# A change to a kernel

A Trainium2 kernel in Tile. Each change is traced through the code before it is run; then its result is given, and at the end why.

## The inputs

From the reference program:

~~~python
D_MODEL = 1024
BATCH = 1
SEQ = 2048
DEPTH = 1
D_MIX = D_MODEL
HG_WIDTH = D_MIX // 2
HG_HEAD_DIM = 128
HG_HEADS = HG_WIDTH // HG_HEAD_DIM
HG_CHUNK = 64
SW_WIDTH = D_MIX - HG_WIDTH
SW_HEAD_DIM = 64
SW_Q_HEADS = SW_WIDTH // SW_HEAD_DIM
SW_KV_HEADS = SW_Q_HEADS // 4
SW_KV_WIDTH = SW_KV_HEADS * SW_HEAD_DIM
WINDOW = 128
ROPE_THETA = 500000.0
ROPE_DIM = SW_HEAD_DIM // 4
DN_ALPHA = (2.0 * DEPTH) ** 0.25
DN_BETA = (8.0 * DEPTH) ** -0.25
LN_EPS = 1e-5
RMS_EPS = 1e-6
IN_SIZES = (HG_WIDTH, HG_WIDTH, HG_WIDTH, HG_WIDTH, SW_WIDTH, SW_KV_WIDTH, SW_KV_WIDTH, SW_WIDTH)
IN_WIDTH = sum(IN_SIZES)
IN_SPLITS = tuple(int(s) for s in np.cumsum(IN_SIZES)[:-1])
_first_inputs = first_inputs
_narrow_inputs = first_inputs
DEPTH_2 = 2
MIX_WIDTH = D_MODEL
BRANCH = MIX_WIDTH // 2
GLA_HEADS = 4
GLA_DK = BRANCH // 2 // GLA_HEADS
GLA_DV = BRANCH // GLA_HEADS
GLA_RANK = 16
GLA_TAU = 16.0
GLA_CHUNK = 64
SGU_GROUPS = 4
SGU_CHUNK = 128
RET_HEADS = 4
CHUNK = 64
def setup_inputs(seed=0):
    out = dict(first_inputs(seed))
    for name, value in second_inputs(seed + 1).items():
        if name != "x":
            out[name + "_2"] = value
    for name, value in third_inputs(seed + 2).items():
        if name != "x":
            out[name + "_3"] = value
    return out
def setup_inputs(seed=0):
    import zlib
    import numpy as np
    out = dict(_drawn_inputs(seed))
    spreads = {}
    factors = {'sinks': 2.676, 'l0_b_a_2': 3.179, 'l0_sgu_ln_b_2': 6.712, 'ml_b_i_3': 8.0}
    for name, (base, spread) in spreads.items():
        noise = np.random.default_rng([zlib.crc32(name.encode()), seed]).standard_normal(out[name].shape)
        drawn = base * np.exp(spread * noise) if base else spread * noise
        out[name] = __import__('jax').numpy.asarray(drawn.astype(out[name].dtype))
    for name, factor in factors.items():
        out[name] = (out[name] * factor).astype(out[name].dtype)
    return out
~~~

## The kernel

This version passes the check below. Parts that the changes do not touch are left out, as marked.

~~~python
from contextlib import ExitStack
import numpy as np
import concourse.bass as bass
import concourse.tile as tile
from concourse import mybir
from concourse._compat import with_exitstack
from concourse.masks import make_identity
F32 = mybir.dt.float32
F32R = mybir.dt.float32r
I32 = mybir.dt.int32
U8 = mybir.dt.uint8
BF16 = mybir.dt.bfloat16
AF = mybir.ActivationFunctionType
ALU = mybir.AluOpType
AX = mybir.AxisListType
PSUM = bass.MemoryType.PSUM
D = 1024
T = 2048
TB = 512
NB = T // TB
NEGB = -1e30
ALPHA1 = float(2.0 ** 0.25)
ALPHA2 = float(4.0 ** 0.25)
RS3 = float(0.375 ** 0.5)
def _r(a, b):
    return np.arange(a, b)
_RET_PERM = np.concatenate([_r(0, 16), _r(32, 48), _r(16, 32), _r(48, 64)])
def _retperm(base):
    return [np.concatenate([base + (2 * g + i) * 64 + _RET_PERM for i in range(2)]) for g in range(2)]
def _grp(base, n):
    return [_r(base + 128 * g, base + 128 * g + 128) for g in range(n)]
# ... lines 32 to 47 left out
def chunks_per_tile(n):
    return 8 if n == 128 else (4 if n == 256 else 2)
def pack_in(w, layer):
    w = np.asarray(w, dtype=np.float32)
    out = []
    for mode, cols in plan(layer):
        s = w[:, cols]
        n = len(cols)
        per = chunks_per_tile(n)
        s = s.reshape(8 // per, per, 128, n).transpose(0, 2, 1, 3).reshape(8 // per, 128, per * n)
        out.append(np.concatenate([s, np.zeros((8 // per, 128, 1024 - per * n), np.float32)], axis=2))
    return np.ascontiguousarray(np.concatenate(out, axis=0))
ORDER = {1: (4, 5, 6, 7, 0, 1, 2, 3), 2: (4, 5, 6, 7, 0, 1, 2, 3), 3: (4, 5, 6, 7, 0, 1, 2, 3), 4: (0, 1, 6, 7, 2, 3, 4, 5)}
def pack_out(w, layer):
    w = np.asarray(w, dtype=np.float32)
    w = w.reshape(8, 128, D)[list(ORDER[layer])]
    s = w.reshape(4, 2, 128, 2, 512).transpose(3, 0, 2, 1, 4).reshape(8, 128, 1024)
    return np.ascontiguousarray(s)
def _const_tables():
# ... lines 67 to 72 left out
    C = np.ones((128, T), f32)
    S = np.zeros((128, T), f32)
# ... lines 75 to 82 left out
    band = np.where((j > tq) & (j <= tq + 128), 0.0, NEGB).astype(f32)
# ... lines 84 to 109 left out
COLS = {}
# ... lines 111 to 116 left out
NCOL = _n
# ... lines 118 to 131 left out
    def put(name, a):
        o, w = COLS[name]
        a = np.asarray(a)
        cols[:a.shape[0], o:o + w] = a.reshape(a.shape[0], w)
# ... lines 136 to 175 left out
    bias = np.where(valid[:, None, :], g["att_rel_bias_3"][0][:, idx].transpose(1, 0, 2), np.float32(NEGB)).astype(f32)
# ... lines 177 to 185 left out
class Build:
    def __init__(self, ctx, tc, I, O, layers=(1, 2, 3, 4), nblk=NB):
        self.tc, self.nc, self.I, self.O = tc, tc.nc, I, O
        self.layers, self.nblk = layers, nblk
        pool = lambda name, bufs, **k: ctx.enter_context(tc.tile_pool(name=name, bufs=bufs, **k))
# ... lines 191 to 201 left out
    def const(self, shape, dt, name):
        return self.c1.tile(shape, dt, tag=name, name=name)
    def u(self, shape=(128, 512), dt=F32):
        return self.up.tile(list(shape), dt, tag="u", name="u")
    def t(self, shape=(128, 512), dt=F32):
        return self.tp.tile(list(shape), dt, tag="t", name="t")
    def g(self, shape=(128, 512)):
        return self.tp.tile(list(shape), F32, tag="g", name="g", bufs=2)
    def hp(self):
        return self.tc.high_priority(offset=2500)
    def later(self, n):
        return self.tc.high_priority(offset=-n)
    def tb(self):
        return self.tp.tile([128, 544], F32, tag="tb", name="tb", bufs=3)
    def pw(self):
        return self.tp.tile([128, 640], F32, tag="pw", name="pw", bufs=3)
    def big(self, i, shape, dt):
        return self.bp.tile(shape, dt, tag=f"big{i}", name="big")
    def s(self, n, tag):
        for w, bufs in ((8, 40), (16, 6), (24, 4), (32, 4), (64, 2)):
            if n <= w:
                return self.sp.tile([128, n], F32, tag=f"s{w}", name=tag, bufs=bufs)
    def acc(self):
        return self.ps_a.tile([128, 512], F32, tag="acc", name="acc")
    def mm(self):
        return self.ps_m.tile([128, 512], F32, tag="mm", name="mm")
    def col(self, name, i=0, n=1, p0=0, p1=128):
        o, w = COLS[name]
        return self.cols[p0:p1, o + i:o + i + n]
    def act(self, out, in_, f, scale=1.0, bias=0.0, accum=None):
        if isinstance(bias, float) and bias != 0.0:
            bias = self.cbias(bias)[:in_.shape[0]]
        if accum is None:
            return self.nc.scalar.activation(out, in_, f, bias=bias, scale=scale)
        return self.nc.scalar.activation(out, in_, f, bias=bias, scale=scale, accum_out=accum)
    def cbias(self, v):
        if v not in self.cb:
            t = self.const([128, 1], F32, f"cb{len(self.cb)}")
            self.nc.vector.memset(t, v)
            self.cb[v] = t
        return self.cb[v]
    def stt(self, out, in0, s, in1, op0, op1):
        return self.nc.vector.scalar_tensor_tensor(out, in0, s, in1, op0, op1)
    def tt(self, out, a, b, op, eng=None):
        return (eng or self.nc.vector).tensor_tensor(out, a, b, op)
    def ts(self, out, a, s1, s2, op0, op1=None, eng=None):
        eng = eng or self.nc.vector
        if op1 is None:
            return eng.tensor_scalar(out, a, s1, None, op0)
        return eng.tensor_scalar(out, a, s1, s2, op0, op1)
    def mmul(self, out, lhsT, rhs, start=True, stop=True):
        return self.nc.tensor.matmul(out, lhsT, rhs, start=start, stop=stop)
    def tr(self, out, in_):
        return self.nc.tensor.transpose(out, in_, self.ident)
    def rstd(self, y, v):
        q = self.s(v.shape[1], "nq")
        self.ts(y.bitcast(I32), v.bitcast(I32), -0.5, 1597463007.0, ALU.mult, ALU.add)
        self.stt(q, y, -0.5, y, ALU.mult, ALU.mult)
        self.tt(q, q, v, ALU.mult)
        self.stt(y, q, 1.5, y, ALU.add, ALU.mult)
        self.stt(q, y, RS3, y, ALU.mult, ALU.mult)
        self.tt(q, q, v, ALU.mult)
        self.stt(q, q, -1.25 / RS3, q, ALU.add, ALU.mult)
        self.stt(y, q, 1.875, y, ALU.add, ALU.mult)
# ... lines 266 to 297 left out
        self.kv = None
# ... lines 299 to 301 left out
        e0, e1, mx = self.s(4, "e0"), self.s(4, "e1"), self.s(4, "e2")
# ... lines 303 to 323 left out
        self.nsk = self.const([128, 8], F32, "nsk")
# ... lines 325 to 351 left out
    def weight(self, src, n=1024, eng=None):
        nc = self.nc
        with self.hp():
            st = self.wst.tile([128, n], F32, tag="wst", name="wst")
            nc.sync.dma_start(st, src[:, 0:n])
            hi = self.whl.tile([128, n], F32R, tag="whi", name="whi")
            lo = self.whl.tile([128, n], F32R, tag="wlo", name="wlo")
            nc.scalar.copy(hi, st)
            self.tt(lo, st, hi.bitcast(F32), ALU.subtract, eng)
        return hi, lo
    def next_w(self, n=1024, eng=None):
        w = self.weight(self.wi[self.wpos], n, eng)
        self.wpos += 1
        return w
    def group(self, ps, w, a, b):
        hi, lo = [x.rearrange("p (k c) -> p k c", k=8) for x in w]
        for k in range(8):
            self.mmul(ps[:, a:b], hi[:, k], self.ah[:, k, a:b], start=(k == 0), stop=False)
            self.mmul(ps[:, a:b], hi[:, k], self.al[:, k, a:b], start=False, stop=False)
            self.mmul(ps[:, a:b], lo[:, k], self.ah[:, k, a:b], start=False, stop=(k == 7))
    def in_b(self):
        ps = self.acc()
        self.group(ps, self.next_w(), 0, TB)
        return ps
    def in_b4(self):
        ps, ws = [], []
        for g in range(4):
            ps.append(self.acc())
            ws.append(self.next_w())
            self.group(ps[g], ws[g], 0, 256)
            if g < 2:
                self.flush()
        for g in range(4):
            self.group(ps[g], ws[g], 256, 512)
        self.flush()
        return ps
    def flush(self):
        if self.pending:
            self.pending.pop(0)()
    def in_a(self, n=512, hook=None):
        per = chunks_per_tile(n)
        acc = [self.acc() for _ in range(4)]
        for j in range(8 // per):
# ... lines 395 to 397 left out
            for t in range(4):
                c = slice(t * 128, t * 128 + 128)
                for i in range(per):
                    k = j * per + i
                    self.mmul(acc[t][:, 0:n], self.ah[:, k, c], hi[:, i], start=(k == 0), stop=False)
                    self.mmul(acc[t][:, 0:n], self.ah[:, k, c], lo[:, i], start=False, stop=False)
                    self.mmul(acc[t][:, 0:n], self.al[:, k, c], hi[:, i], start=False, stop=(k == 7))
            if hook:
                hook(j)
        return acc
    def gate(self, ps, out, half=0.5):
        with self.hp():
            self.act(out, ps, AF.Tanh, scale=half)
            self.stt(out, out, 1.0, ps, ALU.add, ALU.mult)
    def load_x(self, b):
        nc = self.nc
        for t in range(4):
            c = slice(t * 128, t * 128 + 128)
            for i in range(2):
                st = self.u()
                nc.sync.dma_start(st, self.I["xt"][b, t, :, i * 512:i * 512 + 512])
                h = self.ah[:, 4 * i:4 * i + 4, c]
                nc.scalar.copy(h, c4(st))
                self.tt(self.al[:, 4 * i:4 * i + 4, c], c4(st), h.bitcast(F32), ALU.subtract)
    def load_xr(self, b):
        self.xr = self.big(b % 2, [128, 4, D], F32)
        for t in range(4):
            self.nc.sync.dma_start(self.xr[:, t], self.I["xr"][b, t])
    def split_mix(self, p, views, scale):
        nc = self.nc
        ps = self.mm()
        for t in range(4):
            self.tr(ps[:, t * 128:t * 128 + 128], views[t])
        self.act(self.ah[:, p], ps, AF.Copy, scale=scale)
        self.stt(self.al[:, p], ps, scale, self.ah[:, p].bitcast(F32), ALU.mult, ALU.subtract)
    def split_ch(self, p, k):
        m = self.mix[:, (k - 4) * 1024 + 512:(k - 4) * 1024 + 1024]
        self.nc.scalar.copy(self.ah[:, p], m)
        self.tt(self.al[:, p], m, self.ah[:, p].bitcast(F32), ALU.subtract, self.nc.gpsimd)
    def mixv(self, t, k):
        return self.mix[:, t * 1024 + k * 128:t * 1024 + k * 128 + 128]
    def out_proj(self, layer, b, split):
# ... lines 440 to 443 left out
        if layer < 4:
            lng, lnb = [self.u() for _ in range(2)], [self.u() for _ in range(2)]
            for i in range(2):
                nc.sync.dma_start(lng[i], self.I["lnp"][2 * layer - 2:2 * layer - 1, i * 512:i * 512 + 512].partition_broadcast(128))
                nc.sync.dma_start(lnb[i], self.I["lnp"][2 * layer - 1:2 * layer, i * 512:i * 512 + 512].partition_broadcast(128))
        acc = [self.acc() for _ in range(4)]
        for j in range(4):
            hi, lo = self.weight(wo[j])
# ... lines 452 to 455 left out
            for i in range(2):
                for t in range(4):
                    self.out_mm(acc[t], t, 2 * j + i, hi[:, i], lo[:, i])
        sts = []
        for t in range(4):
            x = self.xr[:, t, 0:512]
            self.stt(x, x, alpha, acc[t], ALU.mult, ALU.add)
            if layer < 4:
                st = self.s(12, "bst")
                nc.vector.bn_stats(st[:, 0:6], x)
                sts.append(st)
        ws = []
        acc = [self.acc() for _ in range(4)]
        for j in range(4):
            hi, lo = self.weight(wo[4 + j])
            ws.append((hi.rearrange("p (k c) -> p k c", k=2), lo.rearrange("p (k c) -> p k c", k=2)))
            if j == 0:
                for i in range(2):
                    for t in range(4):
                        self.out_mm(acc[t], t, i, ws[0][0][:, i], ws[0][1][:, i])
        for t in range(4):
            for k in range(2, 8):
                hi, lo = ws[k // 2]
                self.out_mm(acc[t], t, k, hi[:, k % 2], lo[:, k % 2])
                if k == 4 and t > 1 and not last:
                    if t == 2:
# ... lines 482 to 484 left out
            x = self.xr[:, t, 512:1024]
            self.stt(x, x, alpha, acc[t], ALU.mult, ALU.add)
            if layer == 4:
                nc.sync.dma_start(self.O[b * TB + t * 128:b * TB + t * 128 + 128, :], self.xr[:, t])
# ... lines 489 to 495 left out
            if not last and t % 2 == 0:
                nm = self.s(1, "nm")
                self.stt(nm, mv[:, 0:1], -1.0, y, ALU.mult, ALU.mult)
                self.act(x, x, AF.Identity, scale=y, bias=nm)
                continue
            for i in range(2):
# ... lines 502 to 506 left out
        if not last:
            self.pending = [lambda: self.split_x(layer, 2, lng, lnb), lambda: self.split_done(layer, 3)]
            if layer == 3:
                self.pending.append(self.rms_row)
    def rms_row(self):
        ss = self.s(8, "ss8")
        for t in range(4):
            for i in range(2):
                sq = self.t()
                self.act(sq, self.xr[:, t, i * 512:i * 512 + 512], AF.Square, accum=ss[:, 4 * i + t:4 * i + t + 1])
        v = self.s(4, "v4")
        self.tt(v, ss[:, 0:4], ss[:, 4:8], ALU.add)
        self.ts(v, v, 1.0 / D, 1e-6, ALU.mult, ALU.add)
        self.rstd(self.rs[:, 0:4], v)
        self.rms_cols()
    def rms_cols(self):
        self.ts(self.rs[:, 4:8], self.rs[:, 0:4], 0.5, None, ALU.mult)
        self.tt(self.rs[:, 8:12], self.rs[:, 0:4], self.rs[:, 0:4], ALU.mult)
        ps = self.mm()
        for t in range(4):
            self.mmul(ps[:, t * 128:t * 128 + 128], self.rs[:, t:t + 1].to_broadcast([128, 128]), self.ident)
        self.RS = self.u()
        self.nc.scalar.copy(self.RS, ps)
# ... lines 530 to 543 left out
    def split_x(self, layer, t, lng, lnb):
        x = self.xr[:, t]
        c = slice(t * 128, t * 128 + 128)
        for j in range(2):
            ps = self.mm()
            for i in range(4):
                k = 4 * j + i
                self.tr(ps[:, i * 128:i * 128 + 128], x[:, k * 128:k * 128 + 128])
            f = self.t()
            for i in range(4):
                k = 8 * (layer - 1) + 4 * j + i
                o = slice(i * 128, i * 128 + 128)
                self.act(f[:, o], ps[:, o], AF.Identity, scale=self.lgn[:, k:k + 1], bias=self.lbn[:, k:k + 1])
            h = self.ah[:, 4 * j:4 * j + 4, c]
            self.nc.vector.tensor_copy(h, c4(f))
# ... lines 559 to 563 left out
    def split_done(self, layer, t):
        x = self.xr[:, t]
        c = slice(t * 128, t * 128 + 128)
        for j in range(2):
            ps = self.mm()
            for i in range(4):
                k = 4 * j + i
                self.tr(ps[:, i * 128:i * 128 + 128], x[:, k * 128:k * 128 + 128])
            h, l = self.ah[:, 4 * j:4 * j + 4, c], self.al[:, 4 * j:4 * j + 4, c]
            if layer < 3:
# ... lines 574 to 581 left out
    def out_mm(self, ps, t, k, hi, lo):
        c = slice(t * 128, t * 128 + 128)
        self.mmul(ps, self.ah[:, k, c], hi, start=(k == 0), stop=False)
        self.mmul(ps, self.ah[:, k, c], lo, start=False, stop=False)
        self.mmul(ps, self.al[:, k, c], hi, start=False, stop=(k == 7))
    def lconst(self, layer, b):
        n = {1: 1280, 2: 1792, 3: 1024, 4: 1920}[layer]
        t = self.lp.tile([128, 1920], F32, tag="lc", name="lc")
        src = self.I[f"lc{layer}"]
        if layer == 1:
            src = src[b]
        self.nc.sync.dma_start(t[:, 0:n], src)
        return t
# ... lines 595 to 603 left out
        self.act(eN, eP, AF.Exp, scale=-scale)
        self.act(eP, eP, AF.Exp, scale=scale)
        em = self.s(12, "em")
        self.act(em, sm, AF.Exp, scale=scale)
        return eP, eN, em
    def masked(self, ps):
        am = self.am[self.am_i]
        self.am_i ^= 1
        self.nc.vector.copy_predicated(c4(am), self.cmask.unsqueeze(1).to_broadcast([128, 4, 128]), c4(ps))
        return am
    def trans4(self, src):
        ps = self.mm()
        for t in range(4):
            self.tr(ps[:, t * 128:t * 128 + 128], src[:, t * 128:t * 128 + 128])
        out = self.t()
        self.nc.scalar.copy(out, ps)
        return out
    def rms_to_mix(self, ps, h, eps):
        ss = self.s(4, "ss")
        for t in range(4):
            self.act(self.mixv(t, h), ps[:, t * 128:t * 128 + 128], AF.Square, accum=ss[:, t:t + 1])
        v = self.s(4, "v4")
        self.ts(v, ss, 1.0 / 128, eps, ALU.mult, ALU.add)
        y = self.s(4, "y4")
        self.rstd(y, v)
        dst = self.mix.rearrange("p (t c) -> p t c", t=4)[:, :, h * 128:h * 128 + 128]
        self.tt(dst, c4(ps), y.unsqueeze(2).to_broadcast([128, 4, 128]), ALU.mult)
    def gate_mix(self, accs, c0, n=512, half=None):
        for t in range(4):
            g = self.g((128, n))
            self.gate(accs[t][:, 0:n], g, 0.5 if half is None else half[:, t:t + 1])
            m = self.mix[:, t * 1024 + c0:t * 1024 + c0 + n]
            self.tt(m, m, g, ALU.mult, self.nc.gpsimd)
    def v_from(self, accs, scale=None):
        with self.hp():
            for t in range(4):
                if scale is None:
                    self.nc.scalar.copy(self.vb[:, t, :, 0:128], c4(accs[t]))
                else:
                    self.act(self.vb[:, t, :, 0:128], c4(accs[t]), AF.Copy, scale=scale[:, t:t + 1])
    def rope1(self, ps, out, C, S):
        sh = self.t()
        with self.hp():
            self.nc.vector.stream_shuffle(sh, ps, [i + 8 if i < 8 else (i - 8 if i < 16 else i) for i in range(32)])
            self.tt(out, ps, C, ALU.mult)
        self.tt(sh, sh, S, ALU.mult)
        self.tt(out, out, sh, ALU.add)
    def layer1(self, b, lc):
        nc = self.nc
        C, S, band = lc[:, 0:512], lc[:, 512:1024], lc[:, 1024:1280]
        first = self.in_b4()
        kt = self.t()
        self.rope1(first[0], kt, C, S)
        xs = self.big(b % 2, [128, 8, TB], F32R)
        K = []
        for kv in range(2):
            kh, kl = xs[:, 2 * kv], xs[:, 2 * kv + 1]
            self.stack_k(kt, kv, kh, kl)
            K.append((kh, kl))
        if b > 0:
            kp = xs[:, 4:8, 384:512]
            for kv in range(2):
                self.stack_k(self.kpv, kv, kp[:, kv], kp[:, 2 + kv])
            K = [(kh, kl, kp[:, kv], kp[:, 2 + kv]) for kv, (kh, kl) in enumerate(K)]
        nc.gpsimd.tensor_copy(self.kpv, kt[:, 384:512])
        vc = self.t()
        with self.hp():
            nc.scalar.copy(vc, first[1])
        ps = self.mm()
        for t in range(4):
            self.tr(ps[:, t * 128:t * 128 + 128], vc[:, t * 128:t * 128 + 128])
        V = xs[:, 4:8, 0:384]
        self.stack_v(c4(ps), V)
        V = [V[:, t] for t in range(4)]
        if b > 0:
            vp = self.u(dt=F32R)[:, 0:384]
            self.stack_v(self.vpv.unsqueeze(1), vp.unsqueeze(1))
            V.append(vp)
        nc.vector.tensor_copy(self.vpv, ps[:, 384:512])
        swa = self.swa(b, 0, [self.stack_q(first[2 + g], C, S) for g in range(2)], K[0], V, band)
        sg = self.mix.rearrange("p (t c) -> p t c", t=4)[:, :, 0:512]
        fs = [sg[:, :, h * 128:h * 128 + 128] for h in range(4)]
        for h in range(4):
            ps = self.in_b()
            with self.hp():
                self.act(fs[h], c4(ps), AF.Sigmoid)
                self.ts(fs[h], fs[h], self.oml[:, h:h + 1], self.lb[:, h:h + 1], ALU.mult, ALU.add)
            if h:
                next(swa)
        qs = []
        for g in range(2):
            qs.append(self.stack_q(self.in_b(), C, S))
            next(swa)
        swa = self.swa(b, 1, qs, K[1], V, band)
        self.v_from(self.in_a(hook=lambda j: next(swa) if j else None))
        kds = []
        for h in range(4):
            kd = self.u()
            self.ts(c4(kd), fs[h], -1.0, 1.0, ALU.mult, ALU.add)
            kds.append(kd)
        self.act(sg, sg, AF.Ln)
        qs = []
        for h in range(4):
            s = self.u()
            self.gate(self.in_b(), s)
            qs.append(s)
            if h < 2:
                next(swa)
        self.load_xr(b)
        for h in range(4):
            self.hgrn_head(h, kds[h], fs[h], qs[h])
        for c in range(4):
            g = self.g()
            self.gate(self.in_b(), g)
            m = self.mix[:, c * 1024 + 512:c * 1024 + 1024]
            self.tt(m, m, g, ALU.mult, nc.gpsimd)
        def split(p):
            k = ORDER[1][p]
            if k < 4:
                self.split_mix(p, [self.mixv(t, k) for t in range(4)], self.half["hgw"][:, k:k + 1])
            else:
                self.split_ch(p, k)
        split, hook = self.early(split)
        self.gate_mix(self.in_a(hook=hook), 0)
        return split
    def early(self, split):
        done = set()
        def once(p):
            if p not in done:
                done.add(p)
                split(p)
        def hook(j):
            if j in (1, 2):
                once(2 * j - 2)
                once(2 * j - 1)
        return once, hook
    def stack_k(self, k, kv, kh, kl):
        src = k[64 * kv:64 * kv + 64]
        for r in (slice(0, 64), slice(64, 128)):
            self.nc.scalar.copy(kh[r], src)
        for r in (slice(0, 64), slice(64, 128)):
            self.tt(kl[r], src, kh[64 * kv:64 * kv + 64].bitcast(F32), ALU.subtract)
    def stack_v(self, src, V):
        for kv in range(2):
            v = V[:, :, 192 * kv:192 * kv + 192].rearrange("p t (w d) -> p t w d", w=3)
            x = src[:, :, 64 * kv:64 * kv + 64]
            self.act(v[:, :, 0:3:2], x.unsqueeze(2).to_broadcast([128, V.shape[1], 2, 64]), AF.Copy, scale=0.5)
            self.stt(v[:, :, 1], x, 0.5, v[:, :, 0].bitcast(F32), ALU.mult, ALU.subtract)
    def stack_q(self, ps, C, S):
        q = self.t()
        self.rope1(ps, q, C, S)
        out = []
        for i in range(2):
            r, o = slice(64 * i, 64 * i + 64), slice(64 - 64 * i, 128 - 64 * i)
            x = self.u(dt=F32R)
            self.nc.scalar.copy(x[r], q[r])
            self.tt(x[o], q[r], x[r].bitcast(F32), ALU.subtract)
            out.append((x, r))
        return out
    def swa(self, b, kv, qs, K, V, band):
        heads = qs[0] + qs[1]
        nxt = self.swa_scores(b, 0, kv, heads, K, band)
        yield
        for t in range(4):
            cur = nxt
            if t < 3:
                nxt = self.swa_scores(b, t + 1, kv, heads, K, band)
            self.swa_out(b, t, kv, cur, V)
            yield
    def swa_scores(self, b, t, kv, heads, K, band):
        nc = self.nc
        off = 128 if b == 0 and t == 0 else 0
        c = slice(t * 128, t * 128 + 128)
        nm, den = self.s(4, "nm"), self.s(4, "den")
        pm = []
        for i in range(2):
            ps = self.mm()
            p = self.t()
            for j in range(2):
                x, r = heads[2 * i + j]
                o = 256 * j
                parts = [(o, K[0][:, (t - 1) * 128:(t + 1) * 128], K[1][:, (t - 1) * 128:(t + 1) * 128])] if t else [(o + 128, K[0][:, 0:128], K[1][:, 0:128])]
                if t == 0 and b > 0:
                    parts.append((o, K[2], K[3]))
                for o1, kh, kl in parts:
                    dst = ps[:, o1:o1 + kh.shape[1]]
                    self.mmul(dst, x[:, c], kh, start=True, stop=False)
                    self.mmul(dst, x[r, c], kl[r], start=False, stop=True)
                h = 4 * kv + 2 * i + j
                nc.vector.tensor_tensor_reduce(out=p[:, o + off:o + 256], in0=ps[:, o + off:o + 256], in1=band[:, off:256], scale=-0.125,
                                               scalar=self.nsk[:, h:h + 1], op0=ALU.add, op1=ALU.min, accum_out=nm[:, 2 * i + j:2 * i + j + 1])
            pm.append(p)
        es = self.s(4, "es")
        self.tt(es, self.col("sinks", 4 * kv, 4), nm, ALU.add)
        self.act(es, es, AF.Exp)
        for j in range(4):
            o = 256 * (j % 2)
            p = pm[j // 2][:, o + off:o + 256]
            self.act(p, p, AF.Exp, scale=-1.0, bias=nm[:, j:j + 1], accum=den[:, j:j + 1])
        self.tt(den, den, es, ALU.add)
        nc.vector.reciprocal(den, den)
        for j in range(4):
            o = 256 * (j % 2)
            p = pm[j // 2][:, o + off:o + 256]
            self.act(p, p, AF.Copy, scale=den[:, j:j + 1])
        return pm
    def swa_out(self, b, t, kv, pm, V):
        nc = self.nc
        kks = [1] if b == 0 and t == 0 else [0, 1]
        pT = {}
        for kk in kks:
            ps = self.mm()
            for n, j in enumerate((0, 2, 1, 3)):
                o = 256 * (j % 2) + 128 * kk
                self.tr(ps[:, n * 128:n * 128 + 128], pm[j // 2][:, o:o + 128])
            hi, lo = self.u(dt=F32R), self.u(dt=F32R)
            nc.scalar.copy(hi, ps)
            self.tt(lo, ps, hi.bitcast(F32), ALU.subtract)
            pT[kk] = hi, lo
        ps = self.mm()
        for i in range(2):
            o = 256 * i
            for kk in kks:
                v = V[t if kk else t - 1][:, 192 * kv + 64 * i:192 * kv + 64 * i + 128]
                for n in range(2):
                    self.mmul(ps[:, o:o + 256], v, pT[kk][n][:, o:o + 256], start=(kk == kks[0] and n == 0), stop=(kk == 1 and n == 1))
        m = self.mix.rearrange("p (c w) -> p c w", c=4)[:, 2 * kv:2 * kv + 2, 512 + 128 * t:640 + 128 * t]
        for i in range(2):
            r, o = slice(64 * i, 64 * i + 64), slice(64 - 64 * i, 128 - 64 * i)
            pv = ps[:, 256 * i:256 * i + 256].rearrange("p (c w) -> p c w", c=2)
            nc.scalar.copy(m[r], pv[o])
            self.tt(m[r], m[r], pv[r], ALU.add)
    def hgrn_head(self, h, kd, lf, qs):
        nc = self.nc
        G = self.t()
        for t in range(4):
# ... lines 840 to 843 left out
        ps = self.mm()
# ... lines 845 to 858 left out
        S = self.S1[:, h]
# ... lines 860 to 879 left out
    def layer2(self, b, lc):
# ... lines 881 to 884 left out
        def proj(ps):
            x = self.u()
            with self.hp():
                nc.scalar.copy(x, ps)
            qk.append(x)
        for ps in self.in_b4():
            proj(ps)
        lrt = self.s(64, "lrt").rearrange("p (t r) -> p t r", t=4)
        for t, ps in enumerate(self.in_a(272)):
# ... lines 894 to 896 left out
        ps = self.mm()
        for t in range(4):
            self.tr(ps[0:16, t * 128:t * 128 + 128], lrt[:, t])
        alr = self.t((96, 512), F32R)
        wa = self.t((96, 256), F32R)
# ... lines 902 to 909 left out
        for g in range(2):
            ps = self.mm()
            self.mmul(ps, wa[:, g * 128:g * 128 + 128], alr)
            ba = self.col("b_a", g)
            self.act(x4[:, g], ps, AF.Abs, bias=ba)
            self.ts(x4[:, 2 + g], ps, ba, 0.0, ALU.add, ALU.min)
        self.act(x4[:, 0:2], x4[:, 0:2], AF.Exp, scale=-1.0)
        self.act(x4[:, 0:2], x4[:, 0:2], AF.Ln, bias=1.0)
        Gs = []
        for g in range(2):
            self.tt(x4[:, g], x4[:, 2 + g], x4[:, g], ALU.subtract)
            nc.vector.tensor_tensor_scan(x4[:, 2 + g], self.rst, x4[:, g], 0.0, ALU.mult, ALU.add)
            Gs.append(x4[:, 2 + g])
        ems = []
        for g in range(2):
            eP, eN, em = self.decays(Gs[g], 1.0 / 16)
            self.stt(qk[g], qk[g], 0.125, eP, ALU.mult, ALU.mult)
            self.tt(qk[2 + g], qk[2 + g], eN, ALU.mult, nc.gpsimd)
            ems.append(em)
        for t, ps in enumerate(self.in_a(256)):
            with self.hp():
# ... lines 931 to 934 left out
        for t, ps in enumerate(self.in_a()):
            s = self.u()
            with self.hp():
                self.act(s, ps, AF.Gelu_apprx_tanh)
            svs.append(s)
        us = []
        for t, ps in enumerate(self.in_a()):
            s = self.u()
            with self.hp():
                self.act(s, ps, AF.Gelu_apprx_tanh)
            us.append(s)
        sps = []
        mv, v, y = self.s(32, "mv32"), self.s(16, "v16"), self.s(16, "y16")
# ... lines 948 to 964 left out
        for t, ps in enumerate(self.in_a()):
# ... lines 966 to 976 left out
        def split(p):
            k = ORDER[2][p]
            sc = self.half["glag"][:, k:k + 1] if k < 4 else 0.5
            self.split_mix(p, [self.mixv(t, k) for t in range(4)], sc)
# ... lines 981 to 983 left out
    def pair_heads(self, g, qd, kd, S, em, finish, coef=None):
        ams = []
        for i in range(2):
            r = slice(64 * i, 64 * i + 64)
            ps = self.mm()
            for t in range(4):
                c = slice(t * 128, t * 128 + 128)
                self.mmul(ps[:, c], kd[r, c], qd[r, c])
            ams.append(self.masked(ps))
        kT = self.trans4(kd)
        inc = self.mm()
# ... lines 995 to 1014 left out
    def ret_tables(self, b):
# ... lines 1016 to 1027 left out
        for c in (c1, c2, c3):
            self.stt(ang, k, -c, ang, ALU.mult, ALU.add)
        self.ts(ang, ang, 3.1415925, -3.1415925, ALU.min, ALU.max)
        C, S = self.u(), self.u()
        self.act(C, ang, AF.Abs)
        self.act(C, C, AF.Sin, scale=-1.0, bias=float(np.pi / 2))
        self.act(S, ang, AF.Sin, scale=self.col("sgn"))
        return C, S
    def layer3(self, b, lc):
# ... lines 1037 to 1040 left out
        C, S = self.ret_tables(b)
        qk = []
        perm = [(i + 16) % 32 for i in range(32)]
        for i in range(4):
# ... lines 1045 to 1052 left out
            self.tt(c4(s), c4(s), gt[:, i // 2, i % 2].unsqueeze(1).to_broadcast([128, 4, 128]), ALU.mult)
            qk.append(s)
        self.v_from(self.in_a())
        for g in range(2):
            self.pair_heads(g, qk[g], qk[2 + g], self.S3[:, g], None, self.groupnorm_to_mix, coef=self.col("cg", g))
        pl = []
        for g in range(4):
# ... lines 1060 to 1066 left out
            for l in range(g + 1):
                d = 1 << l
                start = 16 - ((2 << g) - (2 << l))
                cur = self.tb()
                self.tt(cur[:, start:528], prev[:, start:528], prev[:, start - d:528 - d], ALU.add, nc.gpsimd if l == 0 else None)
                prev = cur
            w = 2 << g
            out = self.u()
            self.stt(out, prev[:, 16:528], 1.0 / w, pb[:, 16:528], ALU.mult, ALU.subtract)
            if b == 0:
                e = self.s(16, "e16")
                self.tt(e, prev[:, 16:32], self.col("cinv", 16 * g, 16), ALU.mult)
                self.tt(out[:, 0:16], e, pb[:, 16:32], ALU.subtract)
            pl.append(out)
        for g in range(4):
            gd = self.g()
# ... lines 1083 to 1086 left out
        def split(p):
            k = ORDER[3][p]
            if k < 4:
                self.split_mix(p, [self.mixv(t, k) for t in range(4)], self.half["retg"][:, k:k + 1])
            else:
                self.split_ch(p, k)
# ... lines 1093 to 1109 left out
    def layer4(self, b, lc):
# ... lines 1111 to 1141 left out
        for t, ps in enumerate(self.in_a(264)):
# ... lines 1143 to 1146 left out
        ps = self.mm()
        for t in range(4):
            self.tr(ps[0:36, t * 128:t * 128 + 128], self.ift[:, t])
        gps = ps
        xd = self.dp.tile([4, 128, D], F32, tag="xd", name="xd")
# ... lines 1152 to 1154 left out
        kv = self.kv = self.big(b % 2, [128, 8, TB], F32R)
# ... lines 1156 to 1158 left out
        for t, ps in enumerate(self.in_a()):
# ... lines 1160 to 1166 left out
            self.ts(sst, sst, rs2[:, t:t + 1], 64e-6, ALU.mult, ALU.add)
            qks.append(qk)
        def qk_out(j):
            if j != 1:
# ... lines 1171 to 1178 left out
            for g in range(4):
                ps2 = self.mm()
                for t in range(4):
                    self.tr(ps2[:, t * 128:t * 128 + 128], qks[t][:, g * 128:g * 128 + 128])
                for i in range(2):
                    r, o = slice(64 * i, 64 * i + 64), slice(64 - 64 * i, 128 - 64 * i)
# ... lines 1185 to 1193 left out
        for t, ps in enumerate(self.in_a(256, hook=qk_out)):
# ... lines 1195 to 1200 left out
        gt = self.ml_gates(gps)
        band = self.band(b, qh, ql, (old, kv), near, far)
        self.v_from(self.in_a(hook=lambda j: next(band)), rs)
        for h in range(4):
            q = self.conv4(h, self.in_b(), RS)
            next(band)
            k = self.conv4(4 + h, self.in_b(), RS)
            next(band)
            next(band)
            self.ml_head(h, q, k, gt)
        self.xr = self.big(1 - b % 2, [128, 4, D], F32)
# ... lines 1212 to 1225 left out
        for i2 in range(2):
            ps = self.mm()
            for t in (2 * i2, 2 * i2 + 1):
                for i in range(2):
                    o = (t % 2) * 256 + i * 128
                    self.tr(ps[:, o:o + 128], cv[i][:, t * 128:t * 128 + 128])
                st = self.s(6, "st6")
                lnp.append(ps[:, (t % 2) * 256:(t % 2) * 256 + 256])
                nc.vector.bn_stats(st, lnp[t])
                nc.vector.bn_aggr(mv[:, 2 * t:2 * t + 2], st)
# ... lines 1236 to 1248 left out
        for t in range(4):
            th = self.g() if t < 2 else self.t()
            with self.hp():
                self.act(th, accs[t], AF.Tanh, scale=hrs[:, t:t + 1])
            ths.append(th)
        ss = self.s(16, "ss16")
        for t in range(4):
# ... lines 1256 to 1266 left out
        def split(p):
            k = ORDER[4][p]
            if k < 2:
                m = self.bandv(k)
                nc.scalar.copy(halves(self.ah[:, p]), m)
                self.tt(halves(self.al[:, p]), m, halves(self.ah[:, p].bitcast(F32)), ALU.subtract, nc.gpsimd)
            else:
                self.split_mix(p, [self.mixv(t, k) for t in range(4)], self.half["mlg"][:, k - 2:k - 1] if k < 6 else 0.25)
        split, hook = self.early(split)
        self.gate_mix(self.in_a(hook=hook), 256, half=hrs)
        return split
    def bandv(self, c):
        return self.mix.rearrange("p (t w) -> p t w", t=4)[:, 2 * c:2 * c + 2, 0:256]
    def band(self, b, qh, ql, kv, near, far):
        units = [(h, tp) for h in range(4) for tp in range(2)]
        nxt = self.band_scores(b, *units[0], qh, ql, kv, near, far)
        for i, (h, tp) in enumerate(units):
            cur = nxt
            if i + 1 < len(units):
                nxt = self.band_scores(b, *units[i + 1], qh, ql, kv, near, far)
            yield
            self.band_out(b, h, tp, cur, kv)
            yield
    def band_scores(self, b, h, tp, qh, ql, kv, near, far):
        nc = self.nc
        r = slice(64 * (h % 2), 64 * (h % 2) + 64)
        shared = None
        probs = []
        for i in range(2):
            t = 2 * tp + i
            c = slice(t * 128, t * 128 + 128)
            w0 = max(0, 4 - t) * 128 if b == 0 else 0
            n0 = max(w0, 384)
            p = self.pw()
            m = self.s(3, "m3")
            mx = 3e38
            parts = [(n0, 640, near[:, h, n0 - 384:256], m[:, 0:1])]
            if w0 < 384:
                parts.append((w0, 384, far[:, w0:384], m[:, 1:2]))
            for a, e, bias, acc in parts:
                k0, k1 = t + a // 128, t + e // 128
                if k0 < 4 < k1:
                    left, right = max(4 - k0, 2), max(k1 - 4, 2)
                    ps = self.mm()
                    runs = [(0, 0, 4 - left, left), (left * 128, 1, 0, right)]
                    o = (left - (4 - k0)) * 128
                else:
                    if a >= 384:
                        shared = shared or (self.mm(), [0])
                        ps, o = shared[0], shared[1][0]
                        shared[1][0] += 256
                    else:
                        ps, o = self.mm(), 0
                    runs = [(o, k0 // 4, k0 % 4, k1 - k0)]
                for at, side, k, n in runs:
                    key = kv[side][:, h, k * 128:(k + n) * 128]
                    dst = ps[:, at:at + n * 128]
                    self.mmul(dst, qh[h][:, c], key, start=True, stop=False)
                    self.mmul(dst, ql[h // 2][r, c], key[r], start=False, stop=True)
                nc.vector.tensor_tensor_reduce(out=p[:, a:e], in0=ps[:, o:o + e - a], in1=bias, scale=-1.0, scalar=mx, op0=ALU.add, op1=ALU.min, accum_out=acc)
                mx = acc
            d = m[:, 2:3]
            self.act(p[:, w0:640], p[:, w0:640], AF.Exp, scale=-1.0, bias=mx, accum=d)
            nc.vector.reciprocal(d, d)
            self.act(p[:, w0:640], p[:, w0:640], AF.Copy, scale=d)
            probs.append(p)
        return probs
    def band_out(self, b, h, tp, probs, kv):
        nc = self.nc
        t0 = 2 * tp
        lo = 4 if b == 0 else t0 + 1
        both = list(range(lo, t0 + 5))
        one = ([] if b == 0 else [(t0, 0)]) + [(t0 + 5, 1)]
        val = lambda k: kv[k // 4][:, 4 + k % 4, h * 128:h * 128 + 128]
        blk = lambda k, i: probs[i][:, (k - t0 - i) * 128:(k - t0 - i) * 128 + 128]
        def turned(blocks):
            ps = self.mm()
            for n, (k, i) in enumerate(blocks):
                self.tr(ps[:, n * 128:n * 128 + 128], blk(k, i))
            return ps[:, 0:128 * len(blocks)]
        full = []
        for a in range(0, len(both), 2):
            ks = both[a:a + 2]
            ps = turned([(k, i) for k in ks for i in range(2)])
            hi, lw = [self.t((128, ps.shape[1]), F32R) for _ in range(2)]
            nc.scalar.copy(hi, ps)
            self.tt(lw, ps, hi.bitcast(F32), ALU.subtract)
            full += [(val(k), x[:, n * 256:n * 256 + 256]) for n, k in enumerate(ks) for x in (hi, lw)]
            if a == 0:
                ps = turned(one)
                e = self.t((128, ps.shape[1]))
                nc.scalar.copy(e, ps)
        o = self.mm()
        for n, (v, x) in enumerate(full):
            self.mmul(o[:, 0:256], v, x, start=(n == 0), stop=(n == len(full) - 1))
            if n == 0:
                for j, (k, i) in enumerate(one):
                    self.mmul(o[:, i * 128:i * 128 + 128], val(k).bitcast(F32), e[:, j * 128:j * 128 + 128], start=False, stop=False)
        r, q = slice(64 * (h % 2), 64 * (h % 2) + 64), slice(64 - 64 * (h % 2), 128 - 64 * (h % 2))
        m = self.mix[:, (2 * (h // 2) + tp) * 1024:(2 * (h // 2) + tp) * 1024 + 256]
        nc.scalar.copy(m[r], o[q, 0:256])
        self.tt(m[r], m[r], o[r, 0:256], ALU.add)
# ... lines 1369 to 1381 left out
        self.act(th, o, AF.Tanh, scale=0.5)
        self.stt(o, th, 1.0, o, ALU.add, ALU.mult)
        return o
    def ml_gates(self, ps):
        nc = self.nc
        ip, lf, az = self.t((4, 512)), self.t((4, 512)), self.t((4, 512))
        bi, bf = self.col("bif", 0, 1, 0, 4), self.col("bif", 0, 1, 32, 36)
        self.act(ip, ps[0:4], AF.Identity, bias=bi)
        self.act(az, ps[32:36], AF.Abs, bias=bf)
        self.ts(lf, ps[32:36], bf, 0.0, ALU.add, ALU.min)
        self.act(az, az, AF.Exp, scale=-1.0)
        self.act(az, az, AF.Ln, bias=1.0)
        self.tt(lf, lf, az, ALU.subtract)
        bc, m = self.t((4, 512)), self.t((4, 512))
# ... lines 1396 to 1401 left out
        R = self.t()
        nc.gpsimd.memset(R, 0.0)
        bcast = lambda a: a.unsqueeze(2).to_broadcast([4, 4, 128])
        M = az
# ... lines 1406 to 1423 left out
        ps = self.mm()
# ... lines 1425 to 1427 left out
        ps = self.mm()
        for t in range(4):
            self.tr(ps[:, t * 128:t * 128 + 128], R[:, t * 128:t * 128 + 128])
        tok = self.s(64, "tok")
        nc.vector.tensor_copy(tok.rearrange("p (t k h) -> p t k h", t=4, k=4), ps.rearrange("p (t k w) -> p t k w", t=4, k=4)[:, :, :, 0:4])
# ... lines 1433 to 1435 left out
    def ml_head(self, h, q, k, gt):
# ... lines 1437 to 1439 left out
        ps = self.mm()
        self.mmul(ps, self.sel[:, h:h + 1].to_broadcast([64, 128]), nM)
        D = self.t()
        self.tt(c4(D), c4(ps), self.amask.unsqueeze(1).to_broadcast([128, 4, 128]), ALU.add)
        for t in range(4):
            c = slice(t * 128, t * 128 + 128)
            self.act(D[:, c], D[:, c], AF.Exp, bias=tok[:, t, 0, h:h + 1])
        ps = self.mm()
        for t in range(4):
# ... lines 1449 to 1451 left out
        ps = self.mm()
        for t in range(4):
            self.tr(ps[:, t * 128:t * 128 + 128], k[:, t * 128:t * 128 + 128])
        kw = self.t()
        self.stt(c4(kw), c4(ps), 2.0 * kc, tok[:, :, 2, h:h + 1].to_broadcast([128, 4, 128]), ALU.mult, ALU.mult)
# ... lines 1457 to 1482 left out
    def run(self):
        self.setup()
        for b in range(self.nblk):
            self.load_x(b)
            if 1 not in self.layers:
                self.load_xr(b)
            for l in self.layers:
                self.wi = self.I[f"wi{l}"]
                self.wpos = 0
                lc = self.lconst(l, b)
                split = {1: self.layer1, 2: self.layer2, 3: self.layer3, 4: self.layer4}[l](b, lc)
                self.out_proj(l, b, split)
def halves(ap):
    return ap.rearrange("p (a b) -> p a b", a=2)
def c4(ap):
    return ap.rearrange("p (a b) -> p a b", a=4)
@with_exitstack
def tile_kernel(ctx: ExitStack, tc: tile.TileContext, I, O, layers=(1, 2, 3, 4), nblk=NB):
    Build(ctx, tc, I, O, layers, nblk).run()
def kernel(**inputs):
# ... lines 1503 to 1506 left out
    feeds, I = {}, {}
    for name, a in arrays.items():
        feeds[f"in_{name}_dram"] = a
        I[name] = nc.dram_tensor(f"in_{name}_dram", a.shape, mybir.dt.from_np(a.dtype), kind="ExternalInput").ap()
    O = nc.dram_tensor("out_0_dram", (T, D), F32, kind="ExternalOutput").ap()
# ... lines 1512 to 1516 left out
~~~

## The check

Each version is built for the chip and then run in the instruction-level simulator with its race detector on. The run must end, and the outputs must be finite and agree with the reference within bounds. A version can fail by a data race, a semaphore race, a deadlock, NaN or inf, wrong values, a read of memory that it has not written, or a refusal by the build. The simulator fills memory that was never written with NaN and refuses most reads of bytes that still belong to an earlier tile. Tile gives a tile its slot at its first write; tiles of one tag take their slots in the order in which the code first writes them, while other ready work may be reordered; a deadlock over slots is found when the kernel is built.

## Change 1, to the kernel above

~~~diff
--- before.py
+++ after.py
@@ -688,8 +688,7 @@
             with self.hp():
                 self.act(fs[h], c4(ps), AF.Sigmoid)
                 self.ts(fs[h], fs[h], self.oml[:, h:h + 1], self.lb[:, h:h + 1], ALU.mult, ALU.add)
-            if h:
-                next(swa)
+            next(swa)
         qs = []
         for g in range(2):
             qs.append(self.stack_q(self.in_b(), C, S))
@@ -707,7 +706,7 @@
             s = self.u()
             self.gate(self.in_b(), s)
             qs.append(s)
-            if h < 2:
+            if h < 3:
                 next(swa)
         self.load_xr(b)
         for h in range(4):
@@ -762,13 +761,12 @@
         return out
     def swa(self, b, kv, qs, K, V, band):
         heads = qs[0] + qs[1]
-        nxt = self.swa_scores(b, 0, kv, heads, K, band)
-        yield
-        for t in range(4):
-            cur = nxt
-            if t < 3:
-                nxt = self.swa_scores(b, t + 1, kv, heads, K, band)
-            self.swa_out(b, t, kv, cur, V)
+        p = []
+        for t in range(6):
+            if t < 4:
+                p.append(self.swa_scores(b, t, kv, heads, K, band))
+            if t > 1:
+                self.swa_out(b, t - 2, kv, p[t - 2], V)
             yield
     def swa_scores(self, b, t, kv, heads, K, band):
         nc = self.nc
@@ -778,9 +776,9 @@
         pm = []
         for i in range(2):
             ps = self.mm()
-            p = self.t()
+            p = self.t() if i else self.pw()
             for j in range(2):
-                x, r = heads[2 * i + j]
+                x, r = heads[i + 2 * j]
                 o = 256 * j
                 parts = [(o, K[0][:, (t - 1) * 128:(t + 1) * 128], K[1][:, (t - 1) * 128:(t + 1) * 128])] if t else [(o + 128, K[0][:, 0:128], K[1][:, 0:128])]
                 if t == 0 and b > 0:
@@ -789,22 +787,24 @@
                     dst = ps[:, o1:o1 + kh.shape[1]]
                     self.mmul(dst, x[:, c], kh, start=True, stop=False)
                     self.mmul(dst, x[r, c], kl[r], start=False, stop=True)
-                h = 4 * kv + 2 * i + j
+            for j in range(2):
+                o = 256 * j
+                h = 4 * kv + i + 2 * j
                 nc.vector.tensor_tensor_reduce(out=p[:, o + off:o + 256], in0=ps[:, o + off:o + 256], in1=band[:, off:256], scale=-0.125,
-                                               scalar=self.nsk[:, h:h + 1], op0=ALU.add, op1=ALU.min, accum_out=nm[:, 2 * i + j:2 * i + j + 1])
+                                               scalar=self.nsk[:, h:h + 1], op0=ALU.add, op1=ALU.min, accum_out=nm[:, i + 2 * j:i + 2 * j + 1])
             pm.append(p)
         es = self.s(4, "es")
         self.tt(es, self.col("sinks", 4 * kv, 4), nm, ALU.add)
         self.act(es, es, AF.Exp)
         for j in range(4):
-            o = 256 * (j % 2)
-            p = pm[j // 2][:, o + off:o + 256]
+            o = 256 * (j // 2)
+            p = pm[j % 2][:, o + off:o + 256]
             self.act(p, p, AF.Exp, scale=-1.0, bias=nm[:, j:j + 1], accum=den[:, j:j + 1])
         self.tt(den, den, es, ALU.add)
         nc.vector.reciprocal(den, den)
         for j in range(4):
-            o = 256 * (j % 2)
-            p = pm[j // 2][:, o + off:o + 256]
+            o = 256 * (j // 2)
+            p = pm[j % 2][:, o + off:o + 256]
             self.act(p, p, AF.Copy, scale=den[:, j:j + 1])
         return pm
     def swa_out(self, b, t, kv, pm, V):
@@ -814,8 +814,8 @@
         for kk in kks:
             ps = self.mm()
             for n, j in enumerate((0, 2, 1, 3)):
-                o = 256 * (j % 2) + 128 * kk
-                self.tr(ps[:, n * 128:n * 128 + 128], pm[j // 2][:, o:o + 128])
+                o = 256 * (j // 2) + 128 * kk
+                self.tr(ps[:, n * 128:n * 128 + 128], pm[j % 2][:, o:o + 128])
             hi, lo = self.u(dt=F32R), self.u(dt=F32R)
             nc.scalar.copy(hi, ps)
             self.tt(lo, ps, hi.bitcast(F32), ALU.subtract)
@@ -1291,7 +1291,7 @@
         nc = self.nc
         r = slice(64 * (h % 2), 64 * (h % 2) + 64)
         shared = None
-        probs = []
+        probs, todo = [], []
         for i in range(2):
             t = 2 * tp + i
             c = slice(t * 128, t * 128 + 128)
@@ -1299,7 +1299,6 @@
             n0 = max(w0, 384)
             p = self.pw()
             m = self.s(3, "m3")
-            mx = 3e38
             parts = [(n0, 640, near[:, h, n0 - 384:256], m[:, 0:1])]
             if w0 < 384:
                 parts.append((w0, 384, far[:, w0:384], m[:, 1:2]))
@@ -1323,14 +1322,17 @@
                     dst = ps[:, at:at + n * 128]
                     self.mmul(dst, qh[h][:, c], key, start=True, stop=False)
                     self.mmul(dst, ql[h // 2][r, c], key[r], start=False, stop=True)
-                nc.vector.tensor_tensor_reduce(out=p[:, a:e], in0=ps[:, o:o + e - a], in1=bias, scale=-1.0, scalar=mx, op0=ALU.add, op1=ALU.min, accum_out=acc)
-                mx = acc
-            d = m[:, 2:3]
+                todo.append((p, m, a, e, ps[:, o:o + e - a], bias, acc))
+            probs.append((p, m, w0))
+        for p, m, a, e, ps, bias, acc in todo:
+            mx = 3e38 if a >= 384 else m[:, 0:1]
+            nc.vector.tensor_tensor_reduce(out=p[:, a:e], in0=ps, in1=bias, scale=-1.0, scalar=mx, op0=ALU.add, op1=ALU.min, accum_out=acc)
+        for p, m, w0 in probs:
+            d, mx = m[:, 2:3], m[:, 1:2] if w0 < 384 else m[:, 0:1]
             self.act(p[:, w0:640], p[:, w0:640], AF.Exp, scale=-1.0, bias=mx, accum=d)
             nc.vector.reciprocal(d, d)
             self.act(p[:, w0:640], p[:, w0:640], AF.Copy, scale=d)
-            probs.append(p)
-        return probs
+        return [p for p, m, w0 in probs]
     def band_out(self, b, h, tp, probs, kv):
         nc = self.nc
         t0 = 2 * tp
~~~

### Trace

1. Hunks in diff order.
- layer1, head loop: `next(swa)` is now called for every h.
- layer1, gate loop: `if h < 2` becomes `if h < 3`.
- `swa`: a six-trip loop with list `p`; output lags scores by two. Touches tags "t", "pw", "mm", "u".
- `swa_scores`: `p` is `self.pw()` for i=0 and `self.t()` for i=1. Heads pair as i, i+2, and the matmuls of both heads precede the reduces. The indices of `h`, `nm`, `pm` change.
- `swa_out`: the transpose source indices change.
- `band_scores`: reduces are deferred through `todo`, then come Exp, reciprocal and scaling per entry of `probs`. Touches the shared "mm" bank, "pw" and `m` columns.

2. Does any `next` run past the end? `swa` yields once for each t in 0..5, so six times. First generator: h=0,1,2,3 give four and `for g in range(2)` gives two, six in all. Second: `hook=lambda j: next(swa) if j else None` runs with n=512, so `chunks_per_tile` is 2 and j is 0..3, giving three; h=0,1,2 give three more. Six again: no StopIteration, and no part of a generator is left unrun. The old count was five and five against `1 + 4` yields.

3. Pipeline by hand.
- t=0: scores 0. t=1: scores 1. t=2: scores 2, out 0.
- t=3: scores 3, out 1. t=4: out 2. t=5: out 3.

`p[t - 2]` always exists when read, so every window tile is written out once.

4. Are three "pw" slots enough in `swa`? Scores 0, 1 and 2 take slots 1, 2 and 3. Scores 3 writes a fourth tile, which needs slot 1; its last readers are out 0's transposes, earlier in code. Those need "mm" and "u" tiles that also precede scores 3. The first pw tile of the second generator is the fifth and needs the slot of p[1], read by out 1 of the first generator. No cycle. The tile is [128, 640] and columns 0:512 are used, so it fits.

5. Tag "t" in `swa`. Before, each scores call held two t tiles and two calls overlapped: four. Now each holds one and three overlap: three. Between calls two are held, as before. `stack_q` adds `q` and `sh` between calls, both last read inside it. Demand does not grow.

6. Tag "u". The bufs are set in left-out `__init__`. In the first generator the query tiles `x` now finish at h=3, one stage sooner. In the second generator, the order after the `kds` is s0, out 1, s1, out 2, s2, out 3, s3. Out 3 needs `pT` hi and lo for two kk, four u tiles, beside four `kds` and three `qs`: eleven. The old code reached 4+2+4 = ten at its last call. Can four `pT` tiles be fewer? The i=1 matmuls reread `pT[0]`, so no. Thus one more u slot could be needed at that point, unless `hgrn_head` frees a kd earlier; its lines are partly left out, and its printed `ps = self.mm()` follows out 3 in tag order. Elsewhere, layer2 holds four `svs` and four `us`, and `qk` may still be live beside them, but that does not fix the number. This is the one count the printed lines cannot close; it is a possibility, not a finding.

7. Head indices. Tile i, column j holds head i+2j. For head j, the tile is `pm[j % 2]` and the offset `256 * (j // 2)`: j=1 gives tile 1, offset 0; j=2 gives tile 0, offset 256; j=3 gives tile 1, offset 256. `nm[:, i + 2 * j]` and `h = 4 * kv + i + 2 * j` agree with `self.col("sinks", 4 * kv, 4)`. In `swa_out` the order (0, 2, 1, 3) is unchanged and reads the same heads. Values agree.

8. The score bank. Both heads of tile i now use the same `r`, rows 64i..64i+63; before, r was 0:64 for one and 64:128 for the other. Does the second head's `start=True` damage the first? The Trainium skill's PSUM page says the flag clears bits over the bank, not data, and head 0's pair of matmuls is already issued complete, so its sums stay. With t=0 and b>0, four groups open and close one after another, safe likewise. TensorE matmuls start and complete in program order, and the reduces read after the last write by Tile's tracking.

9. First tile, b=0, t=0: off=128, so columns 128:256 and 384:512 are written in ps and p. Exp and Copy use `o + off:o + 256`; `kks = [1]` reads `o + 128` only. No unwritten column is read, pw columns 512:640 included.

10. `band_scores`, names. `mx = 3e38 if a >= 384 else m[:, 0:1]`: near parts start at 384 or 512, far parts below 384. The near entry precedes its far entry in `todo`, so m[:, 0:1] is written first. `d, mx = m[:, 2:3], m[:, 1:2] if w0 < 384 else m[:, 0:1]` parses as a pair whose second member is conditional. For b=0, t=0, w0=512 gives m[:, 0:1], right. Tuples bind their own p, m, ps, bias, acc, so no late binding.

11. Shared near bank. At tp=1, t=2 writes ps[:, 0:256], then t=3 writes 256:512 with `start=True` before the first reduce. Group one is finished, so data survive. Same-bank accesses of two engines are serialised by Tile, so the t=2 reduce merely waits for the t=3 matmul, which takes no new slot. At tp=0, b>0, the t=0 near part has k0=3, k1=5, hence its own tile; t=1 uses the shared one.

12. Deadlock over "pw" and "mm" in band. A unit takes two pw tiles, and the next unit's two come before `band_out`: four against three. The fourth waits for `band_out`'s transposes, whose "mm" tiles follow this unit's. Held meanwhile: the t=1 near and far tiles, two, as in the old order. The t=0 reduces write the third pw tile and depend on nothing of t=1 beyond the shared bank, so they can run ahead although coded later. At most four mm tiles per unit, and the held set is unchanged: no new cycle.

13. layer1 buffers. `load_xr(b)` reuses `big(b % 2)`, the tag of `xs`. Out 3, the last reader of V in xs, is at h=2, before it. `swa_out` writes mix columns 512 up, while `fs` and `sg` use 0:512, so the earlier start does not clash.

14. Weighing. Indices, yields, pw order and bank flags all close. The riskiest new access is the fourth pw tile of `swa`, closed by `self.swa_out(b, t - 2, kv, p[t - 2], V)` preceding the next scores. The residual risk is the eleventh u tile, a build deadlock if the pool has ten. The forecast is a pass.

Verdict before the run: it passes the check (chance of passing: 83 in 100).

### Result

The version passed the check.

## Why change 1 passed

A near version failed with a data race:

~~~text
PsumBankConflict: PSUM bank conflict (core 0): PE WRITE(mm_553) and the earlier PE WRITE(mm_553) both use PSUM bank 7, partitions 0-31, and nothing orders them: the earlier instruction is PE instruction #246 and engine PE is only synchronized with PE instructions through #220. PSUM collision: two Tensor Engine matmuls from different row tiles (stationary operands at SBUF partitions 0 and 64, tiling mode 64x128) write the same PSUM bank quadrant (partitions 0-127 and 0-127) without ordering. The PE array runs different row tiles of one tiling mode concurrently; on trn2 this is NRT error 1004 (PSUM_COLLISION) at 4 or more fp32 columns per matmul and silently wrong sums at 1-2 columns.
[cut]
~~~

From that version to this one (the hunks that bear on the fault; 5 others are left out):

~~~diff
--- before.py
+++ after.py
@@ -779,7 +777,7 @@
         for i in range(2):
             ps = self.mm()
-            p = self.t()
+            p = self.t() if i else self.pw()
             for j in range(2):
-                x, r = heads[2 * i + j]
+                x, r = heads[i + 2 * j]
                 o = 256 * j
                 parts = [(o, K[0][:, (t - 1) * 128:(t + 1) * 128], K[1][:, (t - 1) * 128:(t + 1) * 128])] if t else [(o + 128, K[0][:, 0:128], K[1][:, 0:128])]
@@ -792,7 +790,7 @@
             for j in range(2):
                 o = 256 * j
-                h = 4 * kv + 2 * i + j
+                h = 4 * kv + i + 2 * j
                 nc.vector.tensor_tensor_reduce(out=p[:, o + off:o + 256], in0=ps[:, o + off:o + 256], in1=band[:, off:256], scale=-0.125,
-                                               scalar=self.nsk[:, h:h + 1], op0=ALU.add, op1=ALU.min, accum_out=nm[:, 2 * i + j:2 * i + j + 1])
+                                               scalar=self.nsk[:, h:h + 1], op0=ALU.add, op1=ALU.min, accum_out=nm[:, i + 2 * j:i + 2 * j + 1])
             pm.append(p)
         es = self.s(4, "es")
~~~

The change makes both heads' matmuls into one bank precede the reduces, so their order on TensorE now matters. `x, r = heads[i + 2 * j]` keeps it safe. `stack_q` gives the four heads rows 0:64, 64:128, 0:64, 64:128, so tile i holds two heads with the same `r`, and both `self.mmul(dst, x[r, c], kl[r], start=False, stop=True)` sit in one row tile.

The near version had `heads[2 * i + j]`, with the reduces already in a second loop. One bank then took a 64-row matmul from partitions 0 and one from 64. The message names exactly those positions, mode 64x128 and one mm tile. It does not name the line; `swa_scores` is likely, because `band_scores` uses one `r` for a whole unit.

The deciding rule is in the message and on the Trainium skill's PSUM page: different row tiles of one tiling mode must not write one bank quadrant unordered, and software must order them.

The original kernel also mixed the two row tiles. There the `tensor_tensor_reduce` of head j stood before head j+1's matmuls. Tile serialises two engines on a bank, so TensorE likely waited for VectorE, which had waited for the first matmul.

On a chip. No chip run of this version is shown, and a pass in the simulator leaves that open.

The trace in hindsight. Step 8 comes nearest to deciding it: it records "Both heads of tile i now use the same `r`", the very fact that keeps the bank safe. It uses it only for the `start=True` question and then leans on TensorE program order, without the row-tile exception on the PSUM page it cites. Step 14 names the fourth pw tile as riskiest instead. Step 7 closes the regrouped indices correctly.

Step 6 rested on the left-out u pool size. Its recount holds: four `kds`, three `qs` and four `pT` tiles make eleven, against ten before. The pass settles that no deadlock over u slots follows, and likewise the pw and mm doubts of steps 4 and 12.

To carry over. When a reduce between two groups of matmuls into one PSUM bank is moved after both, check the start partitions of the stationary operands: partial-row matmuls of one tiling mode from different row tiles that write one bank quadrant then need another ordering, separate banks or the same row tile.
